# A change to a kernel

A Trainium2 kernel in Tile. Each change is traced through the code before it is run; then its result is given, and at the end why.

## The inputs

From the reference program:

~~~python
D_MODEL = 1024
BATCH = 1
SEQ = 1024
DEPTH = 1
DEC_BATCH = 8
DEC_SEQ = 4
PAST_LEN = 4096
PAGE_SIZE = 128
HEAD_DIM = 64
N_HEADS_A = 8
N_KV_A = 2
WINDOW_A = 128
B_PAIRS = ((128, 1), (512, 4), (2048, 16))
N_GROUPS_B = 3
HEADS_PER_GROUP_B = 4
POOL_WINDOWS = (2, 4, 8, 16)
POOL_GROUP_WIDTH = 64
POOL_STATE = 15
WIDTH_A = N_HEADS_A * HEAD_DIM
WIDTH_B = HEADS_PER_GROUP_B * HEAD_DIM
WIDTH_C = len(POOL_WINDOWS) * POOL_GROUP_WIDTH
PROJ_SIZES = (WIDTH_A, N_KV_A * HEAD_DIM, N_KV_A * HEAD_DIM, WIDTH_A,
              N_GROUPS_B * WIDTH_B, N_GROUPS_B * WIDTH_B, N_GROUPS_B * WIDTH_B, WIDTH_B,
              WIDTH_C, WIDTH_C, 3 * D_MODEL)
D_IN = 2 * WIDTH_A + 2 * N_KV_A * HEAD_DIM + 3 * N_GROUPS_B * WIDTH_B + WIDTH_B + 2 * WIDTH_C + 3 * D_MODEL
BLOCK = 128
RMS_EPS = 1e-6
NEG_INF = -1e30
kernel_name = 'hybrid_gated_swa_dilated_pool_step'
_drawn_inputs = setup_inputs
def setup_inputs(seed: int = 0) -> dict:
    key = jax.random.key(seed)
    ks = jax.random.split(key, 17)
    def nrm(k, shape, scale):
        return jax.random.normal(k, shape, jnp.float32) * scale
    kv_b = [(DEPTH, DEC_BATCH, 2, w, HEADS_PER_GROUP_B, HEAD_DIM) for (w, _) in B_PAIRS]
    return {
        'x_prompt': nrm(ks[0], (BATCH, SEQ, D_MODEL), 1.0),
        'x_sample': nrm(ks[1], (DEC_BATCH, DEC_SEQ, D_MODEL), 1.0),
        'state_a': nrm(ks[2], (DEPTH, DEC_BATCH, 2, WINDOW_A, N_KV_A, HEAD_DIM), 1.0),
        'state_b1': nrm(ks[3], kv_b[0], 1.0),
        'state_b2': nrm(ks[4], kv_b[1], 1.0),
        'state_b3': nrm(ks[5], kv_b[2], 1.0),
        'state_c': nrm(ks[6], (DEPTH, DEC_BATCH, POOL_STATE, WIDTH_C), 1.0),
        'norm_w': 1.0 + nrm(ks[7], (DEPTH, D_MODEL), 0.1),
        'final_norm_w': 1.0 + nrm(ks[8], (D_MODEL,), 0.1),
        'w_in': nrm(ks[9], (DEPTH, D_MODEL, D_IN), D_MODEL ** -0.5),
        'sink_a': nrm(ks[10], (DEPTH, N_HEADS_A), 0.5),
        'w_proj_a': nrm(ks[11], (DEPTH, WIDTH_A, D_MODEL), WIDTH_A ** -0.5),
        'w_proj_b': nrm(ks[12], (DEPTH, WIDTH_B, D_MODEL), WIDTH_B ** -0.5),
        'w_proj_c': nrm(ks[13], (DEPTH, WIDTH_C, D_MODEL), WIDTH_C ** -0.5),
        'w_pool': nrm(ks[14], (DEPTH, len(POOL_WINDOWS), POOL_GROUP_WIDTH, POOL_GROUP_WIDTH), POOL_GROUP_WIDTH ** -0.5),
        'pool_scale': 1.0 + nrm(ks[15], (DEPTH, WIDTH_C), 0.1),
        'w_out': nrm(ks[16], (DEPTH, D_MODEL, D_MODEL), 0.5 * D_MODEL ** -0.5),
    }
def setup_inputs(seed=0):
    import zlib
    import numpy as np
    out = dict(_drawn_inputs(seed))
    spreads = {}
    factors = {'sink_a': 8.0, 'pool_scale': 4.471}
    for name, (base, spread) in spreads.items():
        noise = np.random.default_rng([zlib.crc32(name.encode()), seed]).standard_normal(out[name].shape)
        drawn = base * np.exp(spread * noise) if base else spread * noise
        out[name] = jnp.asarray(drawn.astype(out[name].dtype))
    for name, factor in factors.items():
        out[name] = (out[name] * factor).astype(out[name].dtype)
    return out
~~~

## The kernel

This version passes the check below. Parts that the changes do not touch are left out, as marked.

~~~python
import numpy as np
import concourse.bass as bass
import concourse.tile as tile
from concourse import mybir
from concourse.masks import make_identity
F32 = mybir.dt.float32
F32R = mybir.dt.float32r
AF = mybir.ActivationFunctionType
ALU = mybir.AluOpType
PSUM = bass.MemoryType.PSUM
DRAM = bass.MemoryType.DRAM
D = 1024
L = 1024
NS = 32
NT = L + NS
CH = ((0, 384), (384, 384), (768, 288))
DIL = (1, 4, 16)
WIN = (128, 512, 2048)
EPS = 1e-6
BIG = 1e30
N_IN = 58
N_TILES = 66
def slopes(n):
    return np.float32(2.0) ** (np.float32(-8.0) * (np.arange(n, dtype=np.float32) + np.float32(1.0)) / np.float32(n))
SL_A = slopes(8)
SL_B = slopes(12)
def slope_of(pair, hd):
    if pair < 4:
        return float(SL_A[pair + 4 * hd])
    g, p = divmod(pair - 4, 2)
    return float(np.float32(SL_B[4 * g + 2 * p + hd]) * np.float32(DIL[g]))
# ... lines 32 to 34 left out
    def table(dist, ok):
        return np.where(ok, dist, BIG).astype(np.float32)
# ... lines 37 to 68 left out
def build(tc, x_p, x_s, w_in, w_pr, w_out, nw, fnw, sink, sinkrow, w_pool, pscale, st_a, st_b1, st_b2, st_b3, st_c,
# ... lines 70 to 72 left out
    pe, act, dve, pool, sp = nc.tensor, nc.scalar, nc.vector, nc.gpsimd, nc.sync
    st_b = (st_b1, st_b2, st_b3)
    o_bp = (b1_p, b2_p, b3_p)
    o_bs = (b1_s, b2_s, b3_s)
    def open_pool(name, bufs=1, **kw):
        cm = tc.tile_pool(name=name, bufs=bufs, **kw)
        return cm, cm.__enter__()
    def close(cm):
        cm.__exit__(None, None, None)
    psum_cm, psum = open_pool("psum", 2, space=PSUM)
    dram_cm, dram = open_pool("dram", 1, space=DRAM)
    const_cm, const = open_pool("const")
    xt_cm, xtp = open_pool("xt")
    wr_cm, wr = open_pool("wr")
    def bank(tag):
        return psum.tile([128, 512], F32, tag=tag, name=f"ps_{tag}")
# ... lines 89 to 97 left out
    def w_load(n):
        if n >= len(seq) or n in raws:
            return
        kind, i = seq[n]
        raw = wr.tile([128, 8, 128], F32, tag="raw", name="w_raw", bufs=1)
        (sp if n == 0 else act).dma_start(out=raw, in_=(w_in if kind == "in" else w_pr)[i])
        raws[n] = raw
    def w_split(n):
        if n >= len(seq) or n in splits:
            return
        w_load(n)
        raw = raws[n]
        if seq[n][0] == "in":
            hi = wr.tile([128, 8, 128], F32R, tag="whi", name="w_hi", bufs=2)
            lo = wr.tile([128, 8, 128], F32R, tag="wlo", name="w_lo", bufs=2)
            act.activation(out=hi, in_=raw, func=AF.Copy)
            dve.tensor_tensor(out=lo, in0=raw, in1=hi.bitcast(F32), op=ALU.subtract)
        else:
            hi = wp_pool[0].tile([128, 8, 128], F32R, tag="phi", name="p_hi")
            lo = wp_pool[0].tile([128, 8, 128], F32R, tag="plo", name="p_lo")
            act.activation(out=hi, in_=raw, func=AF.Copy, scale=0.25)
            dve.scalar_tensor_tensor(out=lo, in0=raw, scalar=0.25, in1=hi.bitcast(F32), op0=ALU.mult, op1=ALU.subtract)
        splits[n] = (hi, lo)
    wp_pool = [None]
    copies = []
    for n in range(8):
        for kv in range(2):
# ... lines 125 to 128 left out
        for kv in range(2):
# ... lines 130 to 133 left out
    def state_copy(k=1):
        for _ in range(k):
            if not copies:
                return
            dst, src = copies.pop()
            rows, cols = src.shape
            parts = 16
            sp.dma_start(out=dst.rearrange("r c -> (r c)").rearrange("(a b) -> a b", a=parts),
                         in_=src.rearrange("r c -> (r c)").rearrange("(a b) -> a b", a=parts))
    side = []
    def pump(k=1):
        for _ in range(k):
            while side:
                try:
                    next(side[0])
                    break
                except StopIteration:
                    side.pop(0)
            else:
                return
    waiting = []
    credit = [0.0]
    def later(ticks, fn):
        waiting.append([ticks, fn])
    def tick(rate):
        for w in waiting:
            w[0] -= 1
        while waiting and waiting[0][0] <= 0:
            waiting.pop(0)[1]()
        credit[0] += rate
        while credit[0] >= 1.0:
            credit[0] -= 1.0
            pump()
    def settle():
        while waiting:
            waiting.pop(0)[1]()
    def drain():
        settle()
        while side:
            pump()
    ident = const.tile([128, 128], F32, name="ident")
    make_identity(nc, ident)
    mhalf = const.tile([128, 1], F32, name="mhalf")
    pool.memset(mhalf, -0.5)
    sink_sb = const.tile([128, 8], F32, name="sink_sb")
    nsink = const.tile([128, 8], F32, name="nsink")
    sinkrow_sb = const.tile([128, 2], F32, name="sinkrow_sb")
    nsinkrow = const.tile([128, 2], F32, name="nsinkrow")
    pw_sb = const.tile([128, 2, 17], F32, name="pw_sb")
    psc_sb = const.tile([128, 2], F32, name="psc_sb")
    nm_a = const.tile([128, 64], F32, name="nm_a")
    z_a = const.tile([128, 64], F32, name="z_a")
    nm_b = [const.tile([128, 32], F32, name=f"nm_b{g}") for g in range(3)]
    z_b = [const.tile([128, 32], F32, name=f"z_b{g}") for g in range(3)]
    qsmp = const.tile([128, 10, 32], F32, name="qsmp")
    ksmp = const.tile([128, 7, 32], F32, name="ksmp")
    vnat = const.tile([32, 7, 128], F32, tag="reuse", name="vnat")
    usmp = const.tile([128, 2, 32], F32, name="usmp")
    osmp = const.tile([128, 6, 32], F32, name="osmp")
    o_scr = [dram.tile([128, 1024], F32, name=f"o_scr{p}") for p in range(10)]
    rz_scr = dram.tile([64, 128], F32, name="rz_scr")
    st_scr = [dram.tile([4, 8, 128], F32, name=f"st_scr{i}") for i in range(2)]
    w_scr = dram.tile([3, 32, 128], F32, name="w_scr")
    xh = xtp.tile([128, 8, NT], F32R, tag="xh", name="xh")
    xl = xtp.tile([128, 8, NT], F32R, tag="xl", name="xl")
    gc1_cm, gc1 = open_pool("gc1")
    up = [gc1.tile([128, 16 + NT], F32, tag=f"c{t}", name=f"up{t}") for t in range(2)]
    at_cm, at0 = open_pool("attn")
    nwb = at0.tile([128, D], F32, tag="bias", name="nwb", bufs=2)
    act.dma_start(out=nwb, in_=bass.AP(tensor=nw.tensor, offset=nw.offset, ap=[[0, 128], [1, D]]))
    def x_tile(i):
        rows = 128 if i < 8 else NS
        xt = at0.tile([128, D], F32, tag=f"q{i % 2}", name="x_nat", bufs=2)
        sp.dma_start(out=xt[:rows], in_=x_p[i * 128:(i + 1) * 128, :] if i < 8 else x_s)
        return xt
    def x_scale(i):
        rows = 128 if i < 8 else NS
        xt = xtiles.pop(i)
        sq = [at0.tile([128, 512], F32, tag="e", name="sq", bufs=4) for _ in range(2)]
        junk = at0.tile([128, D], mybir.dt.bfloat16, tag="pt", name="junk", bufs=3)
        ss = at0.tile([128, 2], F32, tag="ss", name="ss", bufs=3)
# ... lines 215 to 221 left out
    def x_turn(i):
        rows = 128 if i < 8 else NS
        sq = xscaled.pop(i)
        c0 = i * 128
        for half in range(2):
            ps = bank("t" if half else "s")
            v = ps.rearrange("p (k t) -> p k t", k=4)[:, :, :rows]
            for k in range(4):
                pe.transpose(ps[:, k * 128:k * 128 + rows], sq[half][:rows, k * 128:(k + 1) * 128], ident[:rows, :rows])
            h = xh[:, 4 * half:4 * half + 4, c0:c0 + rows]
            act.activation(out=h, in_=v, func=AF.Copy)
            dve.tensor_tensor(out=xl[:, 4 * half:4 * half + 4, c0:c0 + rows], in0=v, in1=h.bitcast(F32), op=ALU.subtract)
    xtiles, xscaled = {}, {}
    def proj_chunk(n, c0, cn, tag="pj"):
        hi, lo = splits[n]
        ps = bank(tag)
        step = 0
        for k in range(8):
            for a, b in ((hi, xh), (hi, xl), (lo, xh)):
                pe.matmul(ps[:, :cn], lhsT=a[:, k, :], rhs=b[:, k, c0:c0 + cn], start=(step == 0), stop=(step == 23))
                step += 1
            if k % 2 == 1:
                yield None
        yield ps
    def run_chunk(n, c0, cn, evac, rate):
        for ps in proj_chunk(n, c0, cn):
            if ps is None:
                tick(rate)
            else:
                evac(c0, cn, ps)
    def project(n, evac, rate=1.0, ncopy=2):
        w_split(n)
        w_split(n + 1)
        later(3, lambda: w_load(n + 2))
        state_copy(ncopy)
        for c0, cn in CH:
            run_chunk(n, c0, cn, evac, rate)
    def attn_pool():
        return at[0]
    at = [None]
    qt, kt, vt, bias_t = {}, {}, {}, {}
    def perm_dst(t, c0, n):
        u0, nu = c0 // 8, n // 8
        return t[:, :, u0:u0 + nu]
    def perm_src(v):
        return v.rearrange("p (u r) -> p r u", r=8)
    def evac_q(pair):
        tiles = [at[0].tile([128, 8, 128], F32R, tag=f"q{hd}", name=f"q{hd}", bufs=2) for hd in range(2)]
# ... lines 270 to 287 left out
    def kv_index(pair):
        return 0 if pair < 4 else pair - 3
    def out_cols(pair):
        p = (pair - 4) % 2
        return slice(128 * p, 128 * p + 128) if pair >= 4 else slice(0, 128)
    def evac_k(pair):
        k1 = [at[0].tile([128, 8, 128], F32R, tag=f"k1{hd}", name=f"k1{hd}", bufs=2) for hd in range(2)]
        k2 = [at[0].tile([128, 8, 128], F32R, tag=f"k2{hd}", name=f"k2{hd}", bufs=2) for hd in range(2)]
# ... lines 296 to 298 left out
        first = {-1: 896, 0: 896, 1: 512, 2: 0}[g]
        win = 128 if g < 0 else WIN[g]
        dst_t = a_p if g < 0 else o_bp[g]
        def evac(c0, cn, ps):
# ... lines 303 to 323 left out
            if lo_t < c0 + n:
                m = c0 + n - lo_t
                kst = at[0].tile([128, 384], F32, tag="kst", name="kst", bufs=2)
                act.activation(out=kst[:, :m], in_=ps[:, lo_t - c0:n], func=AF.Copy)
                def rows_out():
                    tp = bank("t")
                    for t in range(m // 128):
                        pe.transpose(tp[:, t * 128:(t + 1) * 128], kst[:, t * 128:(t + 1) * 128], ident)
                    ko = at[0].tile([128, 3, 128], F32, tag="ko", name="ko", bufs=2)
                    dve.tensor_copy(out=ko.rearrange("p t c -> p (t c)")[:, :m], in_=tp[:, :m])
                    r0 = win - L + lo_t
                    sp.dma_start(out=dst_t[0, r0:r0 + m, out_cols(pair)].rearrange("(t p) c -> p t c", p=128), in_=ko[:, :m // 128, :])
                later(4, rows_out)
        return evac
    def evac_v(pair):
        v = at[0].tile([128, 8, 128], F32, tag="v", name="v", bufs=3)
        vst = at[0].tile([128, 8, 128], F32, tag="vst", name="vst", bufs=1)
# ... lines 341 to 345 left out
        def evac(c0, cn, ps):
# ... lines 347 to 353 left out
            vs = at[0].tile([128, 32], F32, tag="vs", name="vs", bufs=2)
            act.activation(out=vs, in_=ps[:, n:n + NS], func=AF.Copy)
            def half_out(half):
                tp = bank("t")
                for t in range(4):
                    pe.transpose(tp[:, t * 128:(t + 1) * 128], vst[:, 4 * half + t, :], ident)
                act.activation(out=v[:, 4 * half:4 * half + 4, :].rearrange("p s c -> p (s c)"), in_=tp, func=AF.Copy)
            def sample_out():
                tp = bank("t")
                pe.transpose(tp[:32, :128], vs, ident)
                act.activation(out=vnat[:, vi, :], in_=tp[:32, :128], func=AF.Copy)
                oc = out_cols(pair)
                if g < 1:
                    sp.dma_start(out=dst_t[1, :, oc], in_=v[:, 7, :])
                else:
                    u0 = 64 if g == 1 else 0
                    r0 = 0 if g == 1 else 1024
                    dst = dst_t[1, r0:r0 + 8 * (128 - u0), oc].rearrange("(u r) c -> u r c", r=8)
                    sp.dma_start(out=dst, in_=v[u0:128, :, :])
# ... lines 373 to 376 left out
    def make_bias(pair):
        g = -1 if pair < 4 else (pair - 4) // 2
        nb = 2 if g == 1 else 1
        t = at[0].tile([128, 2, 2, 256], F32, tag="bias", name="bias", bufs=2)
        for hd in range(2):
# ... lines 382 to 390 left out
    def geometry(pair, b):
        g = -1 if pair < 4 else (pair - 4) // 2
        if g <= 0:
            if b == 0:
                return 0, 0, 128, 0, 128, [0]
            return 128 * (b - 1), 0, 256, 0, 0, [b - 1, b]
        if g == 1:
            h, c = divmod(b, 4)
            return 0, 0, 256, h, 0, [c, c + 4]
        c, h = divmod(b, 2)
        return 256 * c, 128 * h, 128, 0, 0, [b]
    e_t, pt_t, o_ps = {}, {}, {}
    def stats(pair, hd, b):
        if pair < 4:
            col = (2 * pair + hd) * 8 + b
            return nm_a[:, col:col + 1], z_a[:, col:col + 1]
        g, p = divmod(pair - 4, 2)
        col = (2 * p + hd) * 8 + b
        return nm_b[g][:, col:col + 1], z_b[g][:, col:col + 1]
    def emit_s(pair, b):
        key0, off, nk, h, boff, _ = geometry(pair, b)
        far = 6 <= pair < 8
        k1, k2 = kt[pair if pair >= 4 else 0]
        ps = bank("s")
        e = at[0].tile([128, 2, 256], F32, tag="e", name="e", bufs=4)
        for hd in range(2):
# ... lines 417 to 423 left out
        for hd in range(2):
# ... lines 425 to 432 left out
    def emit_t(pair, b):
# ... lines 434 to 437 left out
        for hd in range(2):
# ... lines 439 to 441 left out
        pt = at[0].tile([128, 512], F32, tag="pt", name="pt", bufs=3)
# ... lines 443 to 449 left out
    def emit_pv(pair, b):
        tiles = geometry(pair, b)[5]
# ... lines 452 to 456 left out
        ps = o_ps[0]
        c0 = (b % 4) * 128
# ... lines 459 to 463 left out
        if b % 4 == 3:
            half = b // 4
            os_ = at[0].tile([128, 512], F32, tag="os", name="os", bufs=2)
# ... lines 467 to 504 left out
    def flush_attention(pair):
        while done["o"] < 8 * (pair + 1):
            tick(1.0)
    def stats_a():
        t = at[0].tile([128, 64], F32, tag="sta", name="sta")
        dve.tensor_tensor(out=t.rearrange("p (i h b) -> p i h b", h=2, b=8), in0=nm_a.rearrange("p (i h b) -> p i h b", h=2, b=8),
                          in1=sink_sb.rearrange("p (h i) -> p i h", h=2).unsqueeze(3).to_broadcast([128, 4, 2, 8]), op=ALU.add)
        act.activation(out=t, in_=t, func=AF.Exp)
        dve.tensor_tensor(out=t, in0=t, in1=z_a, op=ALU.add)
        dve.reciprocal(out=t, in_=t)
        tp = bank("t")
        pe.transpose(tp[:64, :128], t, ident)
        r = at[0].tile([64, 128], F32, tag="str", name="str")
        dve.tensor_copy(out=r, in_=tp[:64, :128])
        sp.dma_start(out=rz_scr, in_=r)
    def stats_b1():
        for i, src in enumerate((nm_b[0], z_b[0])):
            tp = bank("t")
            pe.transpose(tp[:32, :128], src, ident)
            r = at[0].tile([64, 128], F32, tag="str", name="str")
            dve.tensor_copy(out=r[:32].rearrange("p (r u) -> p r u", r=8), in_=tp[:32, :128].rearrange("p (u r) -> p r u", r=8))
            for hd in range(4):
                sp.dma_start(out=st_scr[i][hd].rearrange("s (b u) -> b s u", u=16),
                             in_=r[8 * hd:8 * hd + 8].rearrange("b (s u) -> b s u", u=16))
    def stats_b(pl):
        nmr = pl.tile([32, 3, 128], F32, name="nmr")
        zr = pl.tile([32, 3, 128], F32, name="zr")
        tmp = pl.tile([32, 3, 128], F32, name="tmpr")
        for i, (dst, src) in enumerate(((nmr, nm_b), (zr, z_b))):
# ... lines 534 to 550 left out
        sp.dma_start(out=w_scr.rearrange("g r u -> r g u"), in_=nmr)
    def sample(pl):
        sb = pl.tile([128, 5, 160], F32, name="sb")
        sp.dma_start(out=sb, in_=c_sb.rearrange("p (t k) -> p t k", t=5))
        near = []
        def load_near(src):
            t = pl.tile([128, 8, 128], F32, tag="near", name="near", bufs=2)
            sp.dma_start(out=t, in_=src)
            near.append(t)
        load_near(kt_a)
        load_near(kt_b1[:, 0])
        qn = pl.tile([128, 10, 2, 32], F32, name="qn")
# ... lines 563 to 567 left out
        qm = pl.tile([128, 6, 2, 128], F32, tag="near_p", name="qm")
# ... lines 569 to 574 left out
        qd = [pl.tile([128, 2, 2, 512], F32, tag="diag", name="qd") for g in range(1)]
        st = pl.tile([128, 40], F32, name="sst")
        es = [pl.tile([128, 160], F32, name=f"es{t}") for t in range(5)]
        kv_tiles = {}
        def load_kv(what, g, nq):
            for half in range(2):
                n = 4 * half + nq
                t = pl.tile([128, 16 + L], F32, tag="kv", name="kv", bufs=5)[:, :1024]
                if what == "k":
                    sp.dma_start(out=t, in_=(kt_b2 if g == 1 else kt_b3)[n])
                else:
                    src = st_b[g][n, 1]
                    step = DIL[g]
                    v = src.rearrange("(j r) c -> j (r c)", r=step)[:, 0:4 * 256]
                    sp.dma_start(out=t, in_=v)
                kv_tiles[what, g, n] = t
# ... lines 591 to 593 left out
        def load_ahead(i):
            while nxt[0] < len(loads) and nxt[0] <= i:
                load_kv(*loads[nxt[0]])
                nxt[0] += 1
# ... lines 598 to 660 left out
        pm_all = pl.tile([128, 2, 2, 2, 128], F32, tag="near_p", name="pm")
        pm = [pm_all[:, t] for t in range(2)]
        pool.memset(pm_all, 0.0)
        pd = pl.tile([128, 2, 2, 512], F32, tag="diag", name="pd")
        pool.memset(pd, 0.0)
        pn = [None] * 5
        def probs(t):
# ... lines 668 to 671 left out
            pn[t] = pl.tile([32, 4, 32], F32, tag="pn", name="pn", bufs=2)
# ... lines 673 to 683 left out
        def pv_new(ps, t, start, stop):
            for half in range(2):
                for p in range(2):
                    r0 = 64 * p + 32 * half
                    vi = 0 if t < 2 else 2 * t - 3 + p
                    pe.matmul(ps[r0:r0 + 32, 0:128], lhsT=pn[t][:, 2 * p + half, :], rhs=vnat[:, vi, :], start=start, stop=stop)
        def finish(ps, o0):
            ot = pl.tile([128, 128], F32, tag="ot", name="ot", bufs=2)
            act.activation(out=ot, in_=ps[:, 0:128], func=AF.Copy)
            yield
            yield
            tp = bank("t")
            pe.transpose(tp[:, 0:128], ot, ident)
            for hh in range(2):
                hs = slice(64 * hh, 64 * hh + 64)
                dve.tensor_copy(out=osmp[hs, o0:o0 + 2, :].rearrange("p a (b t) -> p a b t", b=2),
                                in_=tp[hs, 0:128].rearrange("p (a b c) -> p a b c", a=2, b=2)[:, :, :, 16 * hh:16 * hh + 16])
        def pv_near(ps, t, start, stop):
            pv_new(ps, t, start, False)
            for nq in range(4):
                for half in range(2):
                    n = 4 * half + nq
                    for p in range(2):
                        r0 = 64 * p + 32 * half
                        rhs = near[3 if t < 2 else 4 + p][:, n, :]
                        pe.matmul(ps[r0:r0 + 32, 0:128], lhsT=pm[t % 2][:, p, half, 32 * nq:32 * nq + 32], rhs=rhs,
                                  start=False, stop=(stop and nq == 3))
                yield
# ... lines 712 to 721 left out
        ps = bank("o")
# ... lines 723 to 741 left out
        kn = pl.tile([32, 7, 128], F32, tag="kv", name="kn", bufs=5)
        for half in range(2):
            tp = bank("t")
            m = 4 if half == 0 else 3
            for i in range(m):
                pe.transpose(tp[:32, 128 * i:128 * i + 128], ksmp[:, 4 * half + i, :], ident)
            dve.tensor_copy(out=kn[:, 4 * half:4 * half + m, :].rearrange("p a c -> p (a c)"), in_=tp[:32, :128 * m])
            yield
        for kv, src in ((0, kn), (1, vnat)):
            for n in range(8):
                rows = slice(4 * n, 4 * n + 4)
                sp.dma_start(out=a_s[n, kv, 124:128, :], in_=src[rows, 0, :])
                for g in range(3):
                    w = WIN[g]
                    sp.dma_start(out=o_bs[g][n, kv, w - 4:w, :].rearrange("i (p c) -> i p c", p=2), in_=src[rows, 1 + 2 * g:3 + 2 * g, :])
            yield
    def pooling(pl, up, oc):
        wpl = [pl.tile([128, 128], F32, name=f"wpl{t}") for t in range(2)]
        diff = oc
        sa = pl.tile([128, 16 + L], F32, tag="kv", name="pool_sa", bufs=5)
        sbb = pl.tile([128, 16 + L], F32, tag="kv", name="pool_sb", bufs=5)
        for t in range(2):
            pool.memset(wpl[t], 0.0)
            for hh in range(2):
                hs = slice(64 * hh, 64 * hh + 64)
                sp.dma_start(out=wpl[t][hs, 64 * hh:64 * hh + 64], in_=w_pool[2 * t + hh])
        ext = pl.tile([128, 2, 8, 20], F32, name="ext")
        ea = pl.tile([128, 8, 20], F32, name="ext_a")
        eb = pl.tile([128, 8, 20], F32, name="ext_b")
        pool.memset(ext, 0.0)
        sp.dma_start(out=ext[:, :, :, 1:16], in_=ct)
        for t in range(2):
            dve.tensor_copy(out=ext[:, t, :, 16:20], in_=usmp[:, t, :].rearrange("p (n i) -> p n i", i=4))
        for t in range(2):
            u = up[t]
            n = 16 + L
            def window(dst, src, sh, base, upto, hs=slice(0, 128), eng=dve):
                eng.tensor_tensor(out=dst[hs, base:upto], in0=src[hs, base:upto], in1=src[hs, base - sh:upto - sh], op=ALU.add)
            if t == 0:
# ... lines 781 to 796 left out
            e = ext[:, t]
            def win_s(dst, src, sh, base, hs=slice(0, 128)):
                dve.tensor_tensor(out=dst[hs, :, base:20], in0=src[hs, :, base:20], in1=src[hs, :, base - sh:20 - sh], op=ALU.add)
            win_s(ea, e, 1, 2)
# ... lines 801 to 816 left out
        for t in range(2):
            tp = bank("t")
            pe.transpose(tp[:15, 0:128], up[t][:, 16 + L - 15:16 + L], ident)
            pe.transpose(tp[:32, 128:256], usmp[:, t, :], ident)
            uo = pl.tile([32, 256], F32, tag="uo", name="uo", bufs=2)
            dve.tensor_copy(out=uo[:15, 0:128], in_=tp[:15, 0:128])
            dve.tensor_copy(out=uo[:, 128:256], in_=tp[:32, 128:256])
            sp.dma_start(out=cp_o[:, 128 * t:128 * t + 128], in_=uo[:15, 0:128])
            for n in range(8):
                sp.dma_start(out=cs_o[n, 11:15, 128 * t:128 * t + 128], in_=uo[4 * n:4 * n + 4, 128:256])
            yield
        sp.dma_start(out=cs_o[:, 0:11, :], in_=st_c[:, 4:15, :])
    for i in range(4):
        xtiles[i] = x_tile(i)
        if i == 1:
            w_load(0)
    act.dma_start(out=sink_sb, in_=bass.AP(tensor=sink.tensor, offset=sink.offset, ap=[[0, 128], [1, 8]]))
    act.dma_start(out=sinkrow_sb, in_=sinkrow)
    act.dma_start(out=pw_sb, in_=c_pw.rearrange("p (t k) -> p t k", t=2))
# ... lines 836 to 841 left out
    at[0] = at0
    ek, ev = evac_k(0), evac_v(0)
    nx = 2
    for c0, cn in ((0, 256), (256, 256), (512, 256), (768, 288)):
# ... lines 846 to 866 left out
    dist_sb[0] = at[0].tile([128, 896], F32, name="dist")
    sp.dma_start(out=dist_sb[0], in_=c_dist)
# ... lines 869 to 877 left out
        pair = 4 + pr
# ... lines 879 to 890 left out
    def evac_u(t):
        def evac(c0, cn, ps):
            m = min(cn, L - c0)
            act.activation(out=up[t][:, 16 + c0:16 + c0 + m], in_=ps[:, :m], func=AF.Copy)
            if cn > m:
                act.activation(out=usmp[:, t, :], in_=ps[:, m:m + NS], func=AF.Copy)
        return evac
# ... lines 898 to 902 left out
    gc2_cm, gc2 = open_pool("gc2")
    gl_cm, gl = open_pool("gl")
    s1_cm, s1 = open_pool("mid1")
    t1c = [gc2.tile([128, NT], F32, tag=f"d{t}", name=f"t1c{t}") for t in range(2)]
    t1 = [gl.tile([128, NT], F32, tag=f"l{i}", name=f"t1_{i}") for i in range(6)]
    oc = [s1.tile([128, NT], F32, name=f"diff{t}") for t in range(2)]
    ghi, glo = [None] * 8, [None] * 8
    def silu2(dst):
        def evac(c0, cn, ps):
            d = dst[:, c0:c0 + cn]
            act.activation(out=d, in_=ps[:, :cn], func=AF.Tanh, scale=0.5)
            dve.scalar_tensor_tensor(out=d, in0=d, scalar=1.0, in1=ps[:, :cn], op0=ALU.add, op1=ALU.mult)
        return evac
    def split_gate(i, g, hp, htag, lp, ltag):
        ghi[i] = hp.tile([128, 16 + NT if htag[0] == "c" else NT], F32R, tag=htag, name=f"ghi{i}")
        glo[i] = lp.tile([128, NT], F32R, tag=ltag, name=f"glo{i}")
        act.activation(out=ghi[i][:, :NT], in_=g, func=AF.Copy)
        dve.tensor_tensor(out=glo[i], in0=g, in1=ghi[i][:, :NT].bitcast(F32), op=ALU.subtract)
    def middle():
# ... lines 922 to 924 left out
        for _ in range(4):
            yield
        py = pooling(s1, up, oc)
        for _ in range(6):
            next(py)
            yield
        for _ in range(10):
# ... lines 932 to 934 left out
        for _ in smp:
# ... lines 936 to 940 left out
        zt = s1.tile([128, 16 + L], F32, tag="kv", name="zt", bufs=5)
        pool.memset(zt, 0.0)
        for kv in range(2):
            for h in range(2):
                sp.dma_start(out=b3_p[kv, 512 * h:512 * h + 512, :].rearrange("(p a) c -> p (a c)", a=4), in_=zt[:, :1024])
    gc_done = [0]
    side.append(middle())
    for t in range(2):
        project(26 + t, silu2(t1c[t]), 1.0)
        gc_done[0] = t + 1
    for i in range(4):
        project(28 + i, silu2(t1[i]), 2.5)
    drain()
    close(s1_cm)
    gh_cm, gh = open_pool("gh")
    s2_cm, s2 = open_pool("mid2")
    def bcast_row(dst, src2d, row0):
        for hd in range(2):
            a = src2d[row0 + 8 * hd:row0 + 8 * hd + 8, :]
            sp.dma_start(out=dst[64 * hd:64 * hd + 64, :],
                         in_=bass.AP(tensor=a.tensor, offset=a.offset, ap=[[0, 64], [1, 1024]]))
    def load_o(pair, rows, row0, tag):
        t = s2.tile([128, NT], F32, tag=tag, name=tag, bufs=2)
        w = s2.tile([128, 1024], F32, tag="wb", name="wb", bufs=2)
        sp.dma_start(out=t[:, :L], in_=o_scr[pair])
        bcast_row(w, rows, row0)
        return t, w
    def gates_ab():
        loaded = [load_o(i, rz_scr, 16 * i, "on") for i in range(2)]
        for i in range(4):
            o, w = loaded.pop(0)
            pool.tensor_tensor(out=o[:, :L], in0=o[:, :L], in1=w, op=ALU.mult)
            if i < 2:
                loaded.append(load_o(i + 2, rz_scr, 16 * (i + 2), "on"))
            dve.tensor_copy(out=o[:, L:NT], in_=osmp[:, i, :])
            dve.tensor_tensor(out=o, in0=o, in1=t1[i], op=ALU.mult)
            split_gate(i, o, gh, f"h{i}", gl, f"l{i}")
            yield
        for p in range(2):
            o = s2.tile([128, NT], F32, tag="on", name="on", bufs=2)
            first = None
            for g in range(3):
                t, w = load_o(4 + 2 * g + p, w_scr[g], 16 * p, "ob")
                pool.tensor_tensor(out=t[:, :L], in0=t[:, :L], in1=w, op=ALU.mult)
                if g == 0:
                    first = t
                elif g == 1:
                    dve.tensor_tensor(out=first[:, :L], in0=first[:, :L], in1=t[:, :L], op=ALU.add)
                else:
                    dve.tensor_tensor(out=o[:, :L].rearrange("p (u r) -> p r u", r=8), in0=first[:, :L].rearrange("p (r u) -> p r u", r=8),
                                      in1=t[:, :L].rearrange("p (r u) -> p r u", r=8), op=ALU.add)
            dve.tensor_copy(out=o[:, L:NT], in_=osmp[:, 4 + p, :])
            yield
            while gb_done[0] <= p:
                yield
            dve.tensor_tensor(out=o, in0=o, in1=t1[4 + p], op=ALU.mult)
            split_gate(4 + p, o, gh, f"h{4 + p}", gl, f"l{4 + p}")
            yield
    gb_done = [0]
    side.append(gates_ab())
    for p in range(2):
        project(32 + p, silu2(t1[4 + p]), 0.5)
        gb_done[0] = p + 1
    drain()
    close(s2_cm)
    m_cm, mp = open_pool("merge")
    wp_pool[0] = mp
    m_t = mp.tile([128, 8, NT], F32, name="m")
    rng = ((0, 4), (4, 6), (6, 8))
    def branch(n_pr, c0, cn, br):
        hi, lo = splits[n_pr]
        pp = bank("s")
        k0, k1 = rng[br]
        step, last = 0, 3 * (k1 - k0) - 1
        for k in range(k0, k1):
            for a, b in ((hi, ghi), (hi, glo), (lo, ghi)):
                pe.matmul(pp[:, :cn], lhsT=a[:, k, :], rhs=b[k][:, c0:c0 + cn], start=(step == 0), stop=(step == last))
                step += 1
        return pp
    def merge_gate(ps, cn):
        th = mp.tile([128, 384], F32, tag="mth", name="mth", bufs=3)
        act.activation(out=th[:, :cn], in_=ps[:, :cn], func=AF.Tanh, scale=0.5)
        return th
    def merge_add(j, br, c0, cn, th, pp):
        dst = m_t[:, 7 - j, c0:c0 + cn]
        out = dst if br == 0 else th[:, :cn]
        dve.scalar_tensor_tensor(out=out, in0=th[:, :cn], scalar=1.0, in1=pp[:, :cn], op0=ALU.add, op1=ALU.mult)
        if br:
            pool.tensor_tensor(out=dst, in0=dst, in1=th[:, :cn], op=ALU.add)
    def project_once(n, c0, cn, tag="pj"):
        for ps in proj_chunk(n, c0, cn, tag):
            pass
        return ps
    wo = [None] * 8
    def out_load(k, pl, tag, **kw):
        raw = pl.tile([128, 1024], F32, tag=tag, name="wo_raw", **kw)
        sp.dma_start(out=raw, in_=w_out[k])
        return raw
    def out_split(k, raw, p1, t1_, p2, t2_):
        hi = p1.tile([128, 1024], F32R, tag=t1_, name=f"wo_hi{k}")
        lo = p2.tile([128, 1024], F32R, tag=t2_, name=f"wo_lo{k}")
        act.activation(out=hi, in_=raw, func=AF.Copy)
        dve.tensor_tensor(out=lo, in0=raw, in1=hi.bitcast(F32), op=ALU.subtract)
        wo[k] = (hi, lo)
    for j in range(8):
        n0 = 34 + 4 * j
        for br, n in enumerate((n0, n0 + 2, n0 + 3)):
            w_split(n)
            if br == 0:
                w_split(n0 + 1)
                w_load(n0 + 2)
            state_copy(2)
            if j == 7 and br == 1:
                w_split(n + 1)
                r = [out_load(0, wr, "raw", bufs=1), out_load(1, gh, "h3"), out_load(2, gl, "l3")]
            elif j == 7 and br == 2:
                out_split(3, r[0], gh, "h4", gl, "l4")
                out_split(4, r[1], gh, "h5", gl, "l5")
                r = [r[2], out_load(6, wr, "raw", bufs=1), out_load(7, wr, "whi", bufs=2)]
            if j == 7 and br == 2:
                ths = []
                for (c0, cn), tag in zip(CH, ("pj", "pj", "o")):
                    ths.append(merge_gate(project_once(n, c0, cn, tag), cn))
                mh = xtp.tile([128, 8, NT], F32R, tag="xh", name="mh")
                ml = xtp.tile([128, 8, NT], F32R, tag="xl", name="ml")
                for (c0, cn), th in zip(CH, ths):
                    merge_add(j, br, c0, cn, th, branch(n0 + 1, c0, cn, br))
                continue
            for ci, (c0, cn) in enumerate(CH):
                ps = project_once(n, c0, cn)
                th = merge_gate(ps, cn)
                if ci == 1:
                    w_split(n0 + (2, 3, 4)[br])
                if ci == 2 and br < 2:
                    w_load(n0 + (3, 4)[br])
                if ci == 2 and br == 2:
                    w_load(n0 + 5)
                merge_add(j, br, c0, cn, th, branch(n0 + 1, c0, cn, br))
                if j == 7 and br == 1:
                    out_split(ci, r[ci], gh, f"h{ci}", gl, f"l{ci}")
                    if ci == 0:
                        r[0] = out_load(3, wr, "raw", bufs=1)
                    else:
                        r[ci] = out_load(3 + ci, gh if ci == 1 else gl, "h3" if ci == 1 else "l3")
    while copies:
        state_copy(1)
    out_split(5, r[0], gc1, "c0", gc2, "d0")
    out_split(6, r[1], gc1, "c1", gc2, "d1")
    out_split(7, r[2], gh, "h3", gl, "l3")
    fw = mp.tile([128, 1024], F32, tag="phi", name="fw")
    sp.dma_start(out=fw, in_=bass.AP(tensor=fnw.tensor, offset=fnw.offset, ap=[[0, 128], [1, 1024]]))
    tiles = [8, 0, 1, 2, 3, 4, 5, 6, 7]
    def m_split(i, k0, k1):
        rows = 128 if i < 8 else NS
        s = slice(128 * i, 128 * i + rows)
        act.activation(out=mh[:, k0:k1, s], in_=m_t[:, k0:k1, s], func=AF.Copy)
        dve.tensor_tensor(out=ml[:, k0:k1, s], in0=m_t[:, k0:k1, s], in1=mh[:, k0:k1, s].bitcast(F32), op=ALU.subtract)
    m_split(8, 1, 8)
    m_split(8, 0, 1)
    m_split(0, 0, 8)
    parts = ((mh, 0), (ml, 0), (mh, 1))
    for ti, i in enumerate(tiles):
        rows = 128 if i < 8 else NS
        t0 = 128 * i
        last = ti == 8
        xr = wr.tile([128, 1024], F32, tag="whi", name="x_res", bufs=2)
        sp.dma_start(out=xr[:rows], in_=x_p[t0:t0 + 128, :] if i < 8 else x_s)
        ss = const.tile([128, 4], F32, tag="fss", name="fss", bufs=2)
        sq = wr.tile([128, 1024], F32, tag="wlo", name="sq_o", bufs=2)
        banks = [bank("pj"), bank("o")]
        def out_mm(k, si, h):
            a, b = parts[si]
            slot = k if last else (k + 1) % 8
            pe.matmul(banks[h][:rows, :], lhsT=a[:, slot, t0:t0 + rows], rhs=wo[7 - slot][b][:, 512 * h:512 * h + 512],
                      start=(k == 0 and si == 0), stop=(k == 7 and si == 2))
        def out_half(h):
            hs = slice(512 * h, 512 * h + 512)
            dve.tensor_tensor(out=xr[:rows, hs], in0=xr[:rows, hs], in1=banks[h][:rows, :], op=ALU.add)
            act.activation(out=sq[:rows, hs], in_=xr[:rows, hs], func=AF.Square, accum_out=ss[:rows, h:h + 1])
        if last:
            for h in range(2):
                for k in range(8):
# ... lines 1123 to 1125 left out
        else:
# ... lines 1127 to 1130 left out
            if ti + 2 < 9:
                m_split(tiles[ti + 2], 0, 8)
            for h in range(2):
                out_half(h)
        pool.tensor_tensor(out=ss[:rows, 2:3], in0=ss[:rows, 0:1], in1=ss[:rows, 1:2], op=ALU.add)
        pool.tensor_scalar(out=ss[:rows, 2:3], in0=ss[:rows, 2:3], scalar1=1.0 / D, scalar2=EPS, op0=ALU.mult, op1=ALU.add)
        pool.tensor_tensor(out=ss[:rows, 3:4], in0=ss[:rows, 2:3], in1=mhalf[:rows], op=ALU.pow)
        dst = y_p[t0:t0 + 128, :] if i < 8 else y_s
        for h in range(2):
            hs = slice(512 * h, 512 * h + 512)
            dve.scalar_tensor_tensor(out=sq[:rows, hs], in0=xr[:rows, hs], scalar=ss[:rows, 3:4], in1=fw[:rows, hs], op0=ALU.mult, op1=ALU.mult)
            (act if last and h else sp).dma_start(out=dst[:, hs], in_=sq[:rows, hs])
    for cm in (m_cm, gh_cm, gl_cm, gc2_cm, gc1_cm, wr_cm, xt_cm, const_cm, dram_cm, psum_cm):
# ... lines 1144 to 1148 left out
    def pair_cols(base, i):
        return np.concatenate([w[:, base + 64 * i:base + 64 * i + 64], w[:, base + 64 * (i + 4):base + 64 * (i + 4) + 64]], axis=1)
# ... lines 1151 to 1164 left out
        for br in range(3):
            c = 4352 + 1024 * br + 128 * j
            blocks.append(w[:, c:c + 128])
    w_in = np.stack(blocks).reshape(N_IN, 8, 128, 128).transpose(0, 2, 1, 3)
    pa = f["w_proj_a"][0].reshape(8, 64, D)
    rows = [np.concatenate([pa[i], pa[i + 4]], axis=0) for i in range(4)]
# ... lines 1171 to 1180 left out
    def far(s, step):
        k = s[:, 0].reshape(8, 128, step, 2, 128)[:, :, :4]
        return k.transpose(0, 4, 2, 3, 1).reshape(8, 128, 1024)
# ... lines 1184 to 1194 left out
_OUTS = [
# ... lines 1196 to 1202 left out
def kernel(**inputs):
# ... lines 1204 to 1207 left out
    for name, a in lay_out(inputs):
        a = np.ascontiguousarray(a)
        arrays[f"in_{name}"] = a
        args.append(nc.dram_tensor(f"in_{name}", a.shape, mybir.dt.from_np(a.dtype), kind="ExternalInput").ap())
    for name, shape, _ in _OUTS:
        args.append(nc.dram_tensor(f"out_{name}", shape, F32, kind="ExternalOutput").ap())
# ... lines 1214 to 1219 left out
~~~

## The check

Each version is built for the chip and then run in the instruction-level simulator with its race detector on. The run must end, and the outputs must be finite and agree with the reference within bounds. A version can fail by a data race, a semaphore race, a deadlock, NaN or inf, wrong values, a read of memory that it has not written, or a refusal by the build. The simulator fills memory that was never written with NaN and refuses most reads of bytes that still belong to an earlier tile. Tile gives a tile its slot at its first write; tiles of one tag take their slots in the order in which the code first writes them, while other ready work may be reordered; a deadlock over slots is found when the kernel is built.

## Change 1, to the kernel above

~~~diff
--- before.py
+++ after.py
@@ -748,12 +748,10 @@
             dve.tensor_copy(out=kn[:, 4 * half:4 * half + m, :].rearrange("p a c -> p (a c)"), in_=tp[:32, :128 * m])
             yield
         for kv, src in ((0, kn), (1, vnat)):
-            for n in range(8):
-                rows = slice(4 * n, 4 * n + 4)
-                sp.dma_start(out=a_s[n, kv, 124:128, :], in_=src[rows, 0, :])
-                for g in range(3):
-                    w = WIN[g]
-                    sp.dma_start(out=o_bs[g][n, kv, w - 4:w, :].rearrange("i (p c) -> i p c", p=2), in_=src[rows, 1 + 2 * g:3 + 2 * g, :])
+            sp.dma_start(out=a_s[:, kv, 124:128, :], in_=src[:, 0, :])
+            for g in range(3):
+                w = WIN[g]
+                sp.dma_start(out=o_bs[g][:, kv, w - 4:w, :], in_=src[:, 1 + 2 * g:3 + 2 * g, :].rearrange("r p c -> r (p c)"))
             yield
     def pooling(pl, up, oc):
         wpl = [pl.tile([128, 128], F32, name=f"wpl{t}") for t in range(2)]
@@ -822,8 +820,7 @@
             dve.tensor_copy(out=uo[:15, 0:128], in_=tp[:15, 0:128])
             dve.tensor_copy(out=uo[:, 128:256], in_=tp[:32, 128:256])
             sp.dma_start(out=cp_o[:, 128 * t:128 * t + 128], in_=uo[:15, 0:128])
-            for n in range(8):
-                sp.dma_start(out=cs_o[n, 11:15, 128 * t:128 * t + 128], in_=uo[4 * n:4 * n + 4, 128:256])
+            sp.dma_start(out=cs_o[:, 11:15, 128 * t:128 * t + 128], in_=uo[:, 128:256])
             yield
         sp.dma_start(out=cs_o[:, 0:11, :], in_=st_c[:, 4:15, :])
     for i in range(4):
@@ -953,59 +950,59 @@
     drain()
     close(s1_cm)
     gh_cm, gh = open_pool("gh")
-    s2_cm, s2 = open_pool("mid2")
-    def bcast_row(dst, src2d, row0):
+    m_cm, mp = open_pool("merge")
+    wp_pool[0] = mp
+    m_t = [None] * 8
+    def slot_tile(i, name):
+        return mp.tile([128, NT], F32, tag=f"m{i}", name=name)
+    for j in range(2):
+        m_t[j] = slot_tile(j, f"m_{j}")
+    def load_o(pair, rows, row0, o_slot, w_slot):
+        t = slot_tile(o_slot, "o_in")
+        sp.dma_start(out=t[:, :L], in_=o_scr[pair])
+        w = slot_tile(w_slot, "w_in")
         for hd in range(2):
-            a = src2d[row0 + 8 * hd:row0 + 8 * hd + 8, :]
-            sp.dma_start(out=dst[64 * hd:64 * hd + 64, :],
-                         in_=bass.AP(tensor=a.tensor, offset=a.offset, ap=[[0, 64], [1, 1024]]))
-    def load_o(pair, rows, row0, tag):
-        t = s2.tile([128, NT], F32, tag=tag, name=tag, bufs=2)
-        w = s2.tile([128, 1024], F32, tag="wb", name="wb", bufs=2)
-        sp.dma_start(out=t[:, :L], in_=o_scr[pair])
-        bcast_row(w, rows, row0)
-        return t, w
+            a = rows[row0 + 8 * hd:row0 + 8 * hd + 8, :]
+            sp.dma_start(out=w[64 * hd:64 * hd + 64, :L], in_=bass.AP(tensor=a.tensor, offset=a.offset, ap=[[0, 64], [1, 1024]]))
+        pool.tensor_tensor(out=t[:, :L], in0=t[:, :L], in1=w[:, :L], op=ALU.mult)
+        return t
+    def idle(n):
+        for _ in range(n):
+            yield
     def gates_ab():
-        loaded = [load_o(i, rz_scr, 16 * i, "on") for i in range(2)]
+        o = [load_o(0, rz_scr, 0, 2, 4), load_o(1, rz_scr, 16, 3, 5)]
+        yield from idle(8)
         for i in range(4):
-            o, w = loaded.pop(0)
-            pool.tensor_tensor(out=o[:, :L], in0=o[:, :L], in1=w, op=ALU.mult)
+            t = o.pop(0)
+            dve.tensor_copy(out=t[:, L:NT], in_=osmp[:, i, :])
+            dve.tensor_tensor(out=t, in0=t, in1=t1[i], op=ALU.mult)
+            yield
+            split_gate(i, t, gh, f"h{i}", gl, f"l{i}")
             if i < 2:
-                loaded.append(load_o(i + 2, rz_scr, 16 * (i + 2), "on"))
-            dve.tensor_copy(out=o[:, L:NT], in_=osmp[:, i, :])
-            dve.tensor_tensor(out=o, in0=o, in1=t1[i], op=ALU.mult)
-            split_gate(i, o, gh, f"h{i}", gl, f"l{i}")
-            yield
+                o.append(load_o(i + 2, rz_scr, 16 * (i + 2), 2 + i, 4 + i))
+            yield from idle(3 if i % 2 == 0 else 5)
+        gates_done[0] = 1
         for p in range(2):
-            o = s2.tile([128, NT], F32, tag="on", name="on", bufs=2)
-            first = None
-            for g in range(3):
-                t, w = load_o(4 + 2 * g + p, w_scr[g], 16 * p, "ob")
-                pool.tensor_tensor(out=t[:, :L], in0=t[:, :L], in1=w, op=ALU.mult)
-                if g == 0:
-                    first = t
-                elif g == 1:
-                    dve.tensor_tensor(out=first[:, :L], in0=first[:, :L], in1=t[:, :L], op=ALU.add)
-                else:
-                    dve.tensor_tensor(out=o[:, :L].rearrange("p (u r) -> p r u", r=8), in0=first[:, :L].rearrange("p (r u) -> p r u", r=8),
-                                      in1=t[:, :L].rearrange("p (r u) -> p r u", r=8), op=ALU.add)
+            parts = [load_o(4 + 2 * g + p, w_scr[g], 16 * p, *((2, 3), (4, 5), (6, 7))[g]) for g in range(3)]
+            yield from idle(10)
+            dve.tensor_tensor(out=parts[0][:, :L], in0=parts[0][:, :L], in1=parts[1][:, :L], op=ALU.add)
+            yield from idle(3)
+            o = slot_tile(3, "o_sum")
+            dve.tensor_tensor(out=o[:, :L].rearrange("p (u r) -> p r u", r=8), in0=parts[0][:, :L].rearrange("p (r u) -> p r u", r=8),
+                              in1=parts[2][:, :L].rearrange("p (r u) -> p r u", r=8), op=ALU.add)
             dve.tensor_copy(out=o[:, L:NT], in_=osmp[:, 4 + p, :])
-            yield
             while gb_done[0] <= p:
                 yield
             dve.tensor_tensor(out=o, in0=o, in1=t1[4 + p], op=ALU.mult)
+            yield
             split_gate(4 + p, o, gh, f"h{4 + p}", gl, f"l{4 + p}")
-            yield
-    gb_done = [0]
+            gates_done[0] = p + 2
+            yield
+    gb_done, gates_done = [0], [0]
     side.append(gates_ab())
     for p in range(2):
-        project(32 + p, silu2(t1[4 + p]), 0.5)
+        project(32 + p, silu2(t1[4 + p]), 1.0)
         gb_done[0] = p + 1
-    drain()
-    close(s2_cm)
-    m_cm, mp = open_pool("merge")
-    wp_pool[0] = mp
-    m_t = mp.tile([128, 8, NT], F32, name="m")
     rng = ((0, 4), (4, 6), (6, 8))
     def branch(n_pr, c0, cn, br):
         hi, lo = splits[n_pr]
@@ -1022,15 +1019,11 @@
         act.activation(out=th[:, :cn], in_=ps[:, :cn], func=AF.Tanh, scale=0.5)
         return th
     def merge_add(j, br, c0, cn, th, pp):
-        dst = m_t[:, 7 - j, c0:c0 + cn]
+        dst = m_t[j][:, c0:c0 + cn]
         out = dst if br == 0 else th[:, :cn]
         dve.scalar_tensor_tensor(out=out, in0=th[:, :cn], scalar=1.0, in1=pp[:, :cn], op0=ALU.add, op1=ALU.mult)
         if br:
             pool.tensor_tensor(out=dst, in0=dst, in1=th[:, :cn], op=ALU.add)
-    def project_once(n, c0, cn, tag="pj"):
-        for ps in proj_chunk(n, c0, cn, tag):
-            pass
-        return ps
     wo = [None] * 8
     def out_load(k, pl, tag, **kw):
         raw = pl.tile([128, 1024], F32, tag=tag, name="wo_raw", **kw)
@@ -1042,8 +1035,11 @@
         act.activation(out=hi, in_=raw, func=AF.Copy)
         dve.tensor_tensor(out=lo, in0=raw, in1=hi.bitcast(F32), op=ALU.subtract)
         wo[k] = (hi, lo)
+    r = {}
     for j in range(8):
         n0 = 34 + 4 * j
+        if j >= 2:
+            m_t[j] = slot_tile(j, f"m_{j}")
         for br, n in enumerate((n0, n0 + 2, n0 + 3)):
             w_split(n)
             if br == 0:
@@ -1051,37 +1047,40 @@
                 w_load(n0 + 2)
             state_copy(2)
             if j == 7 and br == 1:
-                w_split(n + 1)
-                r = [out_load(0, wr, "raw", bufs=1), out_load(1, gh, "h3"), out_load(2, gl, "l3")]
+                w_split(n0 + 3)
+                r[0] = out_load(0, wr, "raw", bufs=1)
+                r[1] = out_load(1, gh, "h3")
+                r[2] = out_load(2, gl, "l3")
             elif j == 7 and br == 2:
-                out_split(3, r[0], gh, "h4", gl, "l4")
-                out_split(4, r[1], gh, "h5", gl, "l5")
-                r = [r[2], out_load(6, wr, "raw", bufs=1), out_load(7, wr, "whi", bufs=2)]
-            if j == 7 and br == 2:
-                ths = []
-                for (c0, cn), tag in zip(CH, ("pj", "pj", "o")):
-                    ths.append(merge_gate(project_once(n, c0, cn, tag), cn))
-                mh = xtp.tile([128, 8, NT], F32R, tag="xh", name="mh")
-                ml = xtp.tile([128, 8, NT], F32R, tag="xl", name="ml")
-                for (c0, cn), th in zip(CH, ths):
-                    merge_add(j, br, c0, cn, th, branch(n0 + 1, c0, cn, br))
-                continue
+                out_split(3, r[3], gh, "h4", gl, "l4")
+                out_split(4, r[4], gh, "h5", gl, "l5")
+                r[6] = out_load(6, wr, "raw", bufs=1)
+                r[7] = out_load(7, wr, "whi", bufs=2)
+            ths = []
             for ci, (c0, cn) in enumerate(CH):
-                ps = project_once(n, c0, cn)
-                th = merge_gate(ps, cn)
+                for ps in proj_chunk(n, c0, cn):
+                    if ps is None:
+                        tick(1.0)
+                ths.append(merge_gate(ps, cn))
                 if ci == 1:
                     w_split(n0 + (2, 3, 4)[br])
-                if ci == 2 and br < 2:
-                    w_load(n0 + (3, 4)[br])
-                if ci == 2 and br == 2:
-                    w_load(n0 + 5)
-                merge_add(j, br, c0, cn, th, branch(n0 + 1, c0, cn, br))
+                if ci == 2:
+                    w_load(n0 + (3, 4, 5)[br])
                 if j == 7 and br == 1:
                     out_split(ci, r[ci], gh, f"h{ci}", gl, f"l{ci}")
                     if ci == 0:
-                        r[0] = out_load(3, wr, "raw", bufs=1)
+                        r[3] = out_load(3, wr, "raw", bufs=1)
                     else:
-                        r[ci] = out_load(3 + ci, gh if ci == 1 else gl, "h3" if ci == 1 else "l3")
+                        r[3 + ci] = out_load(3 + ci, gh if ci == 1 else gl, "h3" if ci == 1 else "l3")
+            if j == 7 and br == 2:
+                mh = xtp.tile([128, 8, NT], F32R, tag="xh", name="mh")
+                ml = xtp.tile([128, 8, NT], F32R, tag="xl", name="ml")
+            if j == 0:
+                while gates_done[0] < (1, 3, 3)[br]:
+                    pump()
+            for (c0, cn), th in zip(CH, ths):
+                merge_add(j, br, c0, cn, th, branch(n0 + 1, c0, cn, br))
+    drain()
     while copies:
         state_copy(1)
     out_split(5, r[0], gc1, "c0", gc2, "d0")
@@ -1090,14 +1089,14 @@
     fw = mp.tile([128, 1024], F32, tag="phi", name="fw")
     sp.dma_start(out=fw, in_=bass.AP(tensor=fnw.tensor, offset=fnw.offset, ap=[[0, 128], [1, 1024]]))
     tiles = [8, 0, 1, 2, 3, 4, 5, 6, 7]
-    def m_split(i, k0, k1):
+    def m_split(i, ks):
         rows = 128 if i < 8 else NS
         s = slice(128 * i, 128 * i + rows)
-        act.activation(out=mh[:, k0:k1, s], in_=m_t[:, k0:k1, s], func=AF.Copy)
-        dve.tensor_tensor(out=ml[:, k0:k1, s], in0=m_t[:, k0:k1, s], in1=mh[:, k0:k1, s].bitcast(F32), op=ALU.subtract)
-    m_split(8, 1, 8)
-    m_split(8, 0, 1)
-    m_split(0, 0, 8)
+        for k in ks:
+            act.activation(out=mh[:, k, s], in_=m_t[k][:, s], func=AF.Copy)
+            dve.tensor_tensor(out=ml[:, k, s], in0=m_t[k][:, s], in1=mh[:, k, s].bitcast(F32), op=ALU.subtract)
+    m_split(8, range(8))
+    m_split(0, range(8))
     parts = ((mh, 0), (ml, 0), (mh, 1))
     for ti, i in enumerate(tiles):
         rows = 128 if i < 8 else NS
@@ -1110,8 +1109,7 @@
         banks = [bank("pj"), bank("o")]
         def out_mm(k, si, h):
             a, b = parts[si]
-            slot = k if last else (k + 1) % 8
-            pe.matmul(banks[h][:rows, :], lhsT=a[:, slot, t0:t0 + rows], rhs=wo[7 - slot][b][:, 512 * h:512 * h + 512],
+            pe.matmul(banks[h][:rows, :], lhsT=a[:, k, t0:t0 + rows], rhs=wo[k][b][:, 512 * h:512 * h + 512],
                       start=(k == 0 and si == 0), stop=(k == 7 and si == 2))
         def out_half(h):
             hs = slice(512 * h, 512 * h + 512)
@@ -1129,7 +1127,7 @@
                     for h in range(2):
                         out_mm(k, si, h)
             if ti + 2 < 9:
-                m_split(tiles[ti + 2], 0, 8)
+                m_split(tiles[ti + 2], range(8))
             for h in range(2):
                 out_half(h)
         pool.tensor_tensor(out=ss[:rows, 2:3], in0=ss[:rows, 0:1], in1=ss[:rows, 1:2], op=ALU.add)
~~~

### Trace

1. Hunks in order.
 - `sample`: eight-way row stores to `a_s` and `o_bs` become one DMA per kv and group.
 - `pooling`: the eight `cs_o` stores become one.
 - Gates: pool `mid2` goes. `merge` opens before `gates_ab`, and temporaries use tags `m2` to `m7`. `drain` moves to after the merge, and `gates_done` is new. The rate of `project(32 + p)` goes from 0.5 to 1.0.
 - `merge_add`: `m_t[j]` replaces slot `7 - j`. `project_once` is removed.
 - Merge loop: `r` becomes a dict, branches move behind the three chunks, and `tick(1.0)` and `pump()` are added.
 - `m_split` and `out_mm`: indexed by k directly.

2. Merged stores. `src[:, 0, :]` is [32,128], and `a_s[:, kv, 124:128, :]` is [8,4,128]. Row 4n+i goes to (n, i), the old mapping: n=0 rows 0-3, n=4 rows 16-19, n=7 rows 28-31. The `o_bs` source, `"r p c -> r (p c)"`, is a contiguous 256 per partition, so SBUF partitions still come from dim 0 alone, as the Trainium skill (SBUF) demands. `cs_o` follows the same pattern. Whether the builder accepts [8,4,128] against [32,128] is not shown by a printed line; element counts and order agree. This stays a small residual.

3. Gate slots. Could a temporary be overwritten while alive? Initially o0=m2, w=m4, o1=m3, w=m5.
 - i=0: `split_gate(0, t, ...)` is emitted before `load_o(2, ..., 2, 4)` takes m2 and m4.
 - i=1 reuses m3 and m5 in the same way; i=2 and i=3 load nothing.
 - p=0: parts are (2,3), (4,5), (6,7). `o_sum` takes m3, whose weight tile was last read by the pool multiply inside `load_o`. parts[0] in m2 and parts[2] in m6 are distinct from m3.
 - p=1 takes m2 and m3 after the p=0 split.

 Each old reader precedes the next tile's first write, so no conflict arises. Columns L:NT of `o` are filled from `osmp` before the full-width multiply. Weight tiles are read only to `:L`.

4. Gates against the merge. For j=0, br=0, `gates_done` must be 1, so `ghi[0..3]` exist when rng (0,4) is read. br=1 requires 3, so 4 and 5 exist. `gb_done` is 2 by then, so the inner `while gb_done[0] <= p` ends and the pump loop terminates. m_t[2] is made at j=2, after the generator's last slot use. m0 and m1 never serve as temporaries. This ordering holds.

5. Weight rotation. In j=0, 36 is split at ci=1 of br0, 37 in br1, 38 in br2, and loads (37, 38, 39) come at ci=2, as before. `whi` alternates over two slots whose earlier users have already issued their matmuls. `phi` for 39 is first written at j=1, after the j=0 branches. The three `mth` tiles of a branch are consumed by `merge_add` before the next branch's first write.

6. Index change. Formerly m slot 7-j paired with `wo[7 - slot]` = wo[j]. Now `mh[:, k]` comes from `m_t[k]` and pairs with `wo[k]`. k=0, 3 and 7 all agree. The start and stop flags still mark the first and last matmul of the bank, which is what the PSUM accumulation rule in the Trainium skill requires.

7. Output weights, j=7. In br=1:
 - `r[0] = out_load(0, wr, "raw", bufs=1)`, r[1] in h3, r[2] in l3.
 - ci=0: `out_split(0, r[0], ...)`, then `r[3]` goes in tag raw.
 - ci=1: `out_split(1, r[1], ...)`, then r[4] goes in h3.
 - ci=2: `out_split(2, r[2], ...)`, then r[5] goes in l3.

 In br=2, r[3] and r[4] are split, then r[6] goes in raw and r[7] in whi. Under the new keys, weights 5, 6 and 7 should be read as r[5], r[6] and r[7].

8. What do the lines after the loop read? The diff keeps `out_split(5, r[0], gc1, "c0", gc2, "d0")` as context. Counting the merge hunk: it starts at old line 1051 with 37 lines, so it ends at 1087, that very line. The next hunk starts at 1090, with `fw = mp.tile`. Lines 1088 and 1089 are therefore unchanged: `out_split(6, r[1], gc1, "c1", gc2, "d1")` and `out_split(7, r[2], gh, "h3", gl, "l3")`. In the old code `r` had been rebuilt as a list [5, 6, 7]. Here the dict still holds raw weights 0, 1 and 2 under those keys.

9. Consequence for slots. A tile's slot is released only when all its accessors are done, these late readers included. Tag l3 has one slot (pool `gl`, bufs 1) and the order t1[3], glo3, r[2], r[5], wo_lo7.
 - r[5]'s DMA needs r[2] released.
 - r[2]'s release needs the subtraction in `out_split(7, r[2], ...)`.
 - That subtraction writes wo_lo7 in l3, which comes after r[5].

 The cycle is r[5] load → release of r[2] → write of wo_lo7 → slot after r[5]. Could reordering open it? The tag's first writes keep code order, so no.

10. The neighbouring tags. In h3, the order is ghi3, r[1], r[4], wo_hi7. r[4] waits for `out_split(6, r[1])`, which writes c1 and d1, not h3. That one could perhaps be met by reordering. In raw, r[3] waits for `out_split(5, r[0])`, which writes c0 and d0; the same holds. Only l3 closes on itself, and it does so on every schedule.

11. If the slots had somehow been granted, the results would be wrong: wo[5..7] would carry weights 0..2. That ranks behind the cycle, since slot allocation happens at build. The unseen shape rule of step 2 would be met earlier, but no printed line supports a refusal. The forecast is a deadlock over the l3 slot, reported when the kernel is built.

Verdict before the run: it deadlocks (chance of passing: 3 in 100).

### Result

The version deadlocked.

~~~text
DeadlockException: Deadlock detected!
Tile wo_raw_9306 (needed by I-9307, InstDMACopy from kernel.py::1030) is waiting for a slot of tag 'raw' of pool 'wr' (bufs=1); all of that tag's slots are held by wo_raw_9269.
Tile ps_pj_9469 (needed by I-9470, InstMatmult from kernel.py::241) is waiting for a slot of tag 'pj' of pool 'psum' (bufs=2); all of that tag's slots are held by ps_pj_9415, ps_pj_9442.
If the tiles on a line above must be live at the same time, raise bufs= for their tag or give some of them another tag.
  line 1212, in kernel: with tile.TileContext(nc) as tc:
~~~

## Trying a fix

Step 8 found this fault, and step 10 named the blocked tag 'raw'. `wo_raw_9306`, needed by I-9307, is likely `r[3]`; `wo_raw_9269` is then `r[0]`, held for `out_split(5, r[0], ...)`. `ps_pj_9469` likely waits behind it. The last three splits need keys 5, 6 and 7.

~~~diff
--- before.py
+++ after.py
@@ -1084,7 +1084,7 @@
     while copies:
         state_copy(1)
-    out_split(5, r[0], gc1, "c0", gc2, "d0")
-    out_split(6, r[1], gc1, "c1", gc2, "d1")
-    out_split(7, r[2], gh, "h3", gl, "l3")
+    out_split(5, r[5], gc1, "c0", gc2, "d0")
+    out_split(6, r[6], gc1, "c1", gc2, "d1")
+    out_split(7, r[7], gh, "h3", gl, "l3")
     fw = mp.tile([128, 1024], F32, tag="phi", name="fw")
     sp.dma_start(out=fw, in_=bass.AP(tensor=fnw.tensor, offset=fnw.offset, ap=[[0, 128], [1, 1024]]))
~~~

`r[0]`, `r[1]` and `r[2]` are now last read before `r[3]`, `r[4]` and `r[5]` take their slots, and `r[5]` is read before `wo_lo7` enters `l3`. No tile is added. The main risk is a second fault that the first one hid: three `pj` chunks in the last branch, or the moved gates. Both have their earlier readers emitted first, so a pass is likely. Chance of passing: 88 in 100.

The patched version passed the check.

The run confirms that keys 5, 6 and 7 cure the deadlock; the version, not run on a chip, also agreed with the reference. The patch adds no order and gives up no part of the change. The feared second fault in the `pj` chunks or the moved gates did not appear. No hunk was tested alone, so the pass bears out the whole version, and the printed code shows no other stale key.

## Why change 1 failed

The rule is from the message and the code: a slot stays held until every reader in the program is done, so a late reader of `r[0]` keeps tag `raw` closed to `r[3]`.

Step 10 let reordering open this. On ACT, however, the copy of `out_split(5, r[0], ...)` stands behind that of `out_split(3, r[3], ...)`, which needs the blocked load. The tanh evacuations of the br=2 chunks stand behind it too, so the third chunk finds no bank. The engine order is inferred, since the message names only slots.

With the right key, `r[0]` ends at `out_split(0, ...)`. The second rule is one of values: `wo[k]` must be split from raw weight k, which the stale keys broke for 5 to 7. In the original kernel the list, rebuilt as weights 5, 6 and 7, protected both.

On a chip. The build stops while the instructions are being ordered, so no program exists and nothing reaches a chip.

The trace in hindsight. Step 8 decided it: the stale keys are the real cause. Step 10 is false in "Only l3 closes on itself" and in leaving `raw` to reordering: the reported cycle is `raw`, with `pj` blocked as well. By the same inferred ACT order its remark on `h3` is also too lenient: `out_split(6, r[1], ...)` stands behind `out_split(4, r[4], ...)`, which needs `r[4]`. Step 11's "a deadlock over the l3 slot" is false for the same reason. The l3 cycle of step 9 follows from the code, but the message does not list it. Its `r[5]` load comes after the blocked `r[3]` load on the sync queue.

The wrong weights of step 11 are a real second fault, never run; the patched version does not have it. Its pass settles step 2's doubt about the [8,4,128] against [32,128] shapes for the build and simulator.

To carry over. When a list that is rebuilt in a loop becomes a dict with fixed keys, check every read after the loop. A stale key can prolong a tile in a one-slot tag past the next load of that tag.
